# A change to a kernel

A Trainium2 kernel in raw Bass. Each change is traced through the code before it is run; then its result is given, and at the end why.

## The inputs

From the reference program:

~~~python
D_MODEL = 1024
BATCH = 1
SEQ = 512
DEPTH = 1
D_MIX = 2 * D_MODEL
SSD_INNER = D_MIX // 2
SSD_HEAD_DIM = 64
SSD_HEADS = SSD_INNER // SSD_HEAD_DIM
SSD_GROUPS = 2
SSD_HEADS_PER_GROUP = SSD_HEADS // SSD_GROUPS
SSD_STATE = 128
CONV_WIDTH = 4
CONV_DIM = SSD_INNER + 2 * SSD_GROUPS * SSD_STATE
CHUNK = 128
POOL_WINDOWS = (2, 4, 8, 16)
POOL_WIDTH = D_MIX - SSD_INNER
POOL_GROUP_DIM = POOL_WIDTH // len(POOL_WINDOWS)
IN_PROJ_DIM = SSD_INNER + CONV_DIM + SSD_HEADS + POOL_WIDTH
MEM_LEN = 256
XATTN_HEADS = 4
XATTN_HEAD_DIM = D_MODEL // XATTN_HEADS
D_FF = int(math.ceil((8 * D_MODEL / 3) / 256) * 256)
EPS = 1e-6
DEPTH_2 = 2
N_A_LAYERS = DEPTH_2 // 2
N_B_LAYERS = DEPTH_2 - N_A_LAYERS
HEAD_DIM = 64
SB_HEADS = D_MODEL // HEAD_DIM
NSA_HEADS = D_MODEL // HEAD_DIM
NSA_KV_GROUPS = 4
NSA_HPG = NSA_HEADS // NSA_KV_GROUPS
CMP_LEN = 32
CMP_STRIDE = 16
CMP_HIDDEN = 256
SEL_LEN = 64
SEL_TOPK = 16
WINDOW = 512
D_FF_2 = 4 * D_MODEL
ROPE_THETA = 500000.0
def setup_inputs(seed=0):
    out = dict(first_inputs(seed))
    for name, value in second_inputs(seed + 1).items():
        if name != "x":
            out[name + "_2"] = value
    return out
def setup_inputs(seed=0):
    import zlib
    import numpy as np
    out = dict(_drawn_inputs(seed))
    spreads = {}
    factors = {'conv_b': 2.851,
     'd_skip': 6.62,
     'ssd_norm': 4.462,
     'pool_scale': 4.826,
     'xattn_norm': 8.0,
     'mem_norm': 8.0,
     'ffn_norm': 4.197,
     'kv_norm_2': 8.0,
     'cmp_pos_2': 2.78,
     'nsa_gate_b_2': 7.194,
     'final_norm_2': 2.87}
    for name, (base, spread) in spreads.items():
        noise = np.random.default_rng([zlib.crc32(name.encode()), seed]).standard_normal(out[name].shape)
        drawn = base * np.exp(spread * noise) if base else spread * noise
        out[name] = __import__('jax').numpy.asarray(drawn.astype(out[name].dtype))
    for name, factor in factors.items():
        out[name] = (out[name] * factor).astype(out[name].dtype)
    return out
~~~

## The kernel

This version passes the check below. Parts that the changes do not touch are left out, as marked.

~~~python
import concourse.bass as bass
from concourse import mybir
import numpy as np
F = mybir.dt.float32
I32 = mybir.dt.int32
R = mybir.dt.float32r
BF = mybir.dt.bfloat16
ALU = mybir.AluOpType
ACT = mybir.ActivationFunctionType
AX = mybir.AxisListType
S, D, ML = 512, 1024, 256
NEG = -1.0e30
COLS = {}
# ... lines 14 to 32 left out
        at, w = CONST[name]
# ... lines 34 to 46 left out
        at = CONST["CNT"][0] + 16 * n
# ... lines 48 to 51 left out
        at = CONST["NEGM"][0] + 32 * b
# ... lines 53 to 69 left out
class Mark:
    def __init__(self, lane, sem, by=1):
        self.lane, self.sem, self.by, self.n, self.values, self.final = lane, sem, by, 0, {}, False
    def up(self, *key):
        self.n += self.by
        self.lane.last = (self.sem, self.n)
        if key:
            assert not self.final or self.values[key] == self.n, (self.sem.name, key)
            assert self.final or key not in self.values, (self.sem.name, key)
            self.values[key] = self.n
        return self.sem, self.by
    def name(self, *key):
        self.values[key] = self.n
    def at(self, *key):
        if not self.final:
            return self.sem, self.by
        return self.sem, self.values[key]
    def now(self):
        return self.sem, self.n
class Skipped:
    def then_inc(self, sem, by):
        return None
class Engine:
# ... lines 93 to 96 left out
    def wait_ge(self, sem, value):
        if self.seen.get(sem.name, 0) < value:
            self.seen[sem.name] = value
            if self.e is not None:
                self.e.wait_ge(sem, value)
# ... lines 102 to 121 left out
        self.copy = e.copy if e else self.skip
        self.dma_start = e.dma_start if e else self.skip
        self.preload_act_table_set = e.preload_act_table_set if e else self.skip
# ... lines 125 to 139 left out
    def next(self):
        b = self.bufs[self.i % len(self.bufs)]
        self.i += 1
        return b
class Pair:
    def __init__(self, hi, lo):
        self.hi, self.lo = hi, lo
def program(nc, A, cols_d, const_d, out_d):
    NR, NH = 5, 4
# ... lines 149 to 155 left out
    def sb(name, shape, dt=F):
        t = nc.alloc_sbuf_tensor_at(name, shape, dt, offset=base[0])
        base[0] += size(shape, dt)
        assert base[0] <= limit, (name, base[0], limit)
        return t
# ... lines 161 to 163 left out
        def sb(self, name, shape, dt=F):
            t = nc.alloc_sbuf_tensor_at(f"{self.tag}_{name}", shape, dt, offset=self.at)
            self.at += size(shape, dt)
            assert self.at <= limit, (name, self.at, limit)
            return t
    cols = sb("cols", [128, NCOLS])
    cst = sb("cst", [128, CONST["TRI"][0]])
    maskb = sb("maskb", [128, 4, 128], BF)
# ... lines 172 to 174 left out
    H = sb("H", [128, 8, S])
    RAW = [sb(f"raw{i}", [128, 1024]) for i in range(NR)]
    WH = [sb(f"wh{i}", [128, 1024], R) for i in range(NH)]
    WL = [sb(f"wl{i}", [128, 1024], R) for i in range(NH)]
    XAT = base[0]
    X = Pair(sb("XH", [128, 8, S], R), sb("XL", [128, 8, S], R))
# ... lines 181 to 184 left out
    tmp = Ring([Buf(sb(f"tmp{i}", [128, S])) for i in range(4)])
# ... lines 186 to 189 left out
    PS = [Buf(nc.alloc_psum_tensor(f"ps{i}", [128, 512], F)) for i in range(8)]
    psr = Ring(PS[0:7])
    NB = PS[7]
# ... lines 193 to 197 left out
    w_in = [mark(s_, f"weights_in_{i}", 16) for i in range(NR)]
    x_in = [mark(s_, f"x_in_{n}", 16) for n in range(4)]
# ... lines 200 to 203 left out
    w_hi, w_lo = mark(a_, "weights_hi"), mark(v_, "weights_lo")
    x_hi, x_lo = mark(a_, "x_hi"), mark(v_, "x_lo")
    h_new, v_made = mark(v_, "h_new"), mark(v_, "dve_made")
    a_made, g_made = mark(a_, "act_made"), mark(g_, "pool_made")
    act_squared = mark(a_, "act_squared")
    proj, turned = mark(pe_, "projected"), mark(pe_, "turned")
    summed, scored, mixed = mark(pe_, "summed"), mark(pe_, "scored"), mark(pe_, "mixed")
    def col(name, k, n=1, p=128):
        at, _ = COLS[name]
        return cols[0:p, at + k:at + k + n]
    def con(name, p0=0, p1=128, a=0, b=None):
        at, w = CONST[name]
        return cst[p0:p1, at + a:at + (w if b is None else b)]
    use = {}
    def plan(buf, ev, *freed):
        assert ev not in use, ev
        use[ev] = (buf.t, buf.freed)
        buf.freed = list(freed)
    def take(e, ev):
        t, freed = use[ev]
        for m, key in freed:
            e.wait_ge(*m.at(*key))
        return t
    def got(ev):
        return use[ev][0]
    def fence(e, stage):
        for lane in (pe_, v_, a_, g_):
            if lane.ends.get(stage) is not None:
                e.wait_ge(*lane.ends[stage])
    RW, RI, U, UI, plain_units = [], {}, [], {}, set()
    raw_done = {}
    def raw(name, ap):
        RI[name] = len(RW)
        RW.append(ap)
        return RI[name]
    def operand(name, kind, r, shape):
        UI[name] = len(U)
        U.append((kind, r, shape))
        return UI[name]
    def unit(name, ap, plain=False):
        r = raw(name, ap)
        q = operand(name, "unit", r, ap.shape[1:])
# ... lines 246 to 251 stand in the diff
        before = pairs_of.get("last")
        q0 = operand(name + ":22", "odd", b, [4, 128])
        q1 = operand(name + ":1", "unit", a, [8, 128])
        operand(name + ":12", "sum", (name, 0), [8, 128])
        operand(name + ":43", "sum", (name, 1), [8, 128])
        raw_done[b] = [(w_lo, (q0,)), (g_made, ("wsum", name, 1))]
        raw_done[a] = [(w_lo, (q1,)), (g_made, ("wsum", name, 1))]
        pairs_of[name] = (a, b, q0, before)
        pairs_of["last"] = name
    def wcols(w, c0, n=128, r0=0, r1=None):
# ... lines 262 to 269 stand in the diff
    def unit_out_pool(half):
        for o in range(4):
            unit(f"op{half}{o}", wcols(w_out, 256 * o, 256, 1024 + 512 * half, 1536 + 512 * half))
    for k in range(8, 12):
        unit(f"xbc{k}", wcols(w_in_, 1024 + 128 * k))
# ... lines 275 to 279 left out
    for k in range(8):
        unit(f"xbc{k}", wcols(w_in_, 1024 + 128 * k))
# ... lines 282 to 316 left out
        for kind, g, c in ffn_jobs(gated, groups):
# ... lines 318 to 347 left out
        kind, o = r // 2 % 2, r % 2
# ... lines 349 to 363 left out
    def shaped(t, i):
        k, n = U[i][2]
        return t[:, 0:k * n].rearrange("p (k n) -> p k n", k=k)
    def raw_tile(r):
        ap = RW[r]
        k, n = ap.shape[1:]
        return RAW[r % NR][:, 0:k * n].rearrange("p (k n) -> p k n", k=k)
    def wait_source(e, i):
        kind, r, _ = U[i]
        if kind == "sum":
            e.wait_ge(*g_made.at("wsum", *r))
        else:
            e.wait_ge(*w_in[r % NR].at(r))
    def source(i):
        kind, r, _ = U[i]
# ... lines 379 to 381 left out
    def sp_weight(e, r):
        if r >= NR:
            for m, key in raw_done[r - NR]:
                e.wait_ge(*m.at(*key))
        e.dma_start(raw_tile(r), RW[r]).then_inc(*w_in[r % NR].up(r))
    nexts = {}
    def act_weights(e, upto):
        for i in range(nexts["hi"], min(upto + 1, len(U))):
            nexts["hi"] = i + 1
            if i in plain_units:
                continue
            wait_source(e, i)
            if i >= NH:
                e.wait_ge(*proj.at("unit", i - NH))
            e.copy(shaped(WH[i % NH], i), source(i)).then_inc(*w_hi.up(i))
    def dve_weights(e, upto):
        for i in range(nexts["lo"], min(upto + 1, len(U))):
            nexts["lo"] = i + 1
            if i in plain_units:
                continue
            wait_source(e, i)
            e.wait_ge(*w_hi.at(i))
            e.tensor_tensor(shaped(WL[i % NH], i), source(i), shaped(WH[i % NH], i).bitcast(F),
                            ALU.subtract).then_inc(*w_lo.up(i))
    def pool_sums(e, name, turned):
        a, b, q0, before = pairs_of[name]
        ta, tb = raw_tile(a), raw_tile(b)
        e.wait_ge(*w_in[b % NR].at(b))
        if turned:
            e.wait_ge(*x_lo.at("t" + turned, 0))
        elif before:
            e.wait_ge(*w_lo.at(UI[before + ":12"]))
        e.tensor_tensor(SU[0][:, 0:4, :], tb[:, 0::2, :], tb[:, 1::2, :], ALU.add).then_inc(*g_made.up())
        e.wait_ge(*g_made.now())
        e.wait_ge(*w_in[a % NR].at(a))
        e.tensor_tensor(SU[0][:, 4:8, :], SU[0][:, 0:4, :], ta[:, 0::2, :], ALU.subtract).then_inc(
            *g_made.up("wsum", name, 0))
        if turned:
            e.wait_ge(*x_lo.at("t" + turned, 1))
        elif before:
            e.wait_ge(*w_lo.at(UI[before + ":43"]))
# ... lines 423 to 426 left out
    def mm(e, out, a, b, start, stop):
        return e.matmul(out, a, b, start=start, stop=stop, skip_group_check=True)
    def project(e, name, x, tag, out, key, nk=8, c=0, k0=0, n=S, m=128):
        i = UI[name]
        e.wait_ge(*w_lo.at(i))
        wh, wl = shaped(WH[i % NH], i), shaped(WL[i % NH], i)
# ... lines 433 to 441 left out
    def act_hi(e, x, tag, k, src, scale=None, n=S):
        if scale is None:
            e.copy(x.hi[:, k, 0:n], src).then_inc(*x_hi.up(tag, k))
        else:
            e.activation(x.hi[:, k, 0:n], src, ACT.Copy, scale=scale).then_inc(*x_hi.up(tag, k))
    def dve_lo(e, x, tag, k, src, scale=None, n=S):
        hi, lo = x.hi[:, k, 0:n], x.lo[:, k, 0:n]
        e.wait_ge(*x_hi.at(tag, k))
        if scale is None:
            e.tensor_tensor(lo, src, hi.bitcast(F), ALU.subtract).then_inc(*x_lo.up(tag, k))
        else:
            e.scalar_tensor_tensor(lo, src, scale, hi.bitcast(F), ALU.mult, ALU.subtract).then_inc(*x_lo.up(tag, k))
    def turns(e, out, blocks):
        for o, p, src, ident in blocks:
            f = e.transpose(out[0:p, o:o + src.shape[0]], src, ident)
        return f
# ... lines 458 to 485 left out
    def act_square(e, n, k, src):
        e.activation(square_of(e, n, k)[:, :], src, ACT.Square).then_inc(*act_squared.up(n, k))
    def pool_add(e, n, k, squared):
        if k and not lone(n, k):
# ... lines 490 to 494 left out
            e.tensor_tensor(a[:, :], a[:, :], got(("sq", n, k))[:, :], ALU.add).then_inc(*g_made.up("acc", n, k))
# ... lines 496 to 519 left out
    def dve_diag(e, n):
        d = take(e, ("diag", n))
        e.wait_ge(*v_made.at("inv", n))
        e.tensor_tensor(d[:, :].rearrange("p (i c) -> p i c", i=4), con("I").unsqueeze(1).to_broadcast([128, 4, 128]),
                        inv(n).unsqueeze(2).to_broadcast([128, 4, 128]), ALU.mult).then_inc(*v_made.up("diag", n))
# ... lines 525 to 530 left out
    def act_rs(e, n, readers):
        e.wait_ge(*mixed.at("spread", n))
        for m, key in readers:
            e.wait_ge(*m.at(*key))
        e.copy(rs[:, :], got(("spread", n))[:, :]).then_inc(*a_made.up("rs", n))
    def scaled(e, n, dst, bank, p=128):
        e.wait_ge(*a_made.at("rs", n))
        return e.tensor_tensor(dst, bank[0:p, :], rs[0:p, :], ALU.mult)
    def add_h(e, ver, was, o, src):
        e.wait_ge(*h_new.at(was, o))
        e.tensor_tensor(H[:, o, :], H[:, o, :], src, ALU.add).then_inc(*h_new.up(ver, o))
    xt = Phase(PH0, "p0").sb("xt", [128, 4, D])
# ... lines 543 to 547 left out
    def mask_of(name):
        at = CONST[name][0] - CONST["TRI"][0]
        return masks[:, at:at + 128]
    def h_x(k):
# ... lines 552 to 571 stand in the diff
                e.wait_ge(*a_made.at("xsq", i - 1))
            e.activation(xscr[:, :], xt[:, i, :], ACT.Square, accum_out=xsum[:, i:i + 1]).then_inc(*a_made.up("xsq", i))
    def sp_start(e, n):
        e.dma_start(xt[:, :, 256 * n:256 * n + 256], xv[:, :, 256 * n:256 * n + 256]).then_inc(*x_in[n].up(0))
# ... lines 576 to 602 stand in the diff
        e.wait_ge(*cst_in.at(0))
        e.tensor_copy(Ib[:, :], con("I"))
        for n, name in enumerate(("NEGT", "NEGC", "NEGS", "NEGM")):
            e.tensor_copy(maskb[:, n, :], mask_of(name))
# ... lines 607 to 610 left out
    ph = Phase(PH0, "mx")
# ... lines 612 to 623 left out
    pads = Ring([Buf(ph.sb(f"pad{i}", [128, 528])) for i in range(2)])
    dtt = ph.sb("dtt", [128, 10, 64])
    early = Phase(PH0 + 4 * 8 * S * 4, "mv")
    pads5 = Ring(pads.bufs + [Buf(early.sb(f"p{i}", [128, 528])) for i in range(3)])
    sums = Ring([Buf(early.sb(f"s{i}", [128, 528])) for i in range(4)])
# ... lines 629 to 635 stand in the diff
    JM += [("pool", g, m) for g in (2, 3) for m in range(2)]
    JM += [("xbc", 0), ("xbc", 1)]
    JM += [("op", 1, o, m) for o in range(4) for m in range(2)]
    JM += [("xbc", k) for k in range(2, 8)]
    JM += [("z", k) for k in range(8)]
    NM = len(JM) - 5
    LAG = 4
    NZ = {k: NM - 3 + k for k in range(8)}
    NOP = {half: max(n for n, j in enumerate(JM) if j[:2] == ("op", half)) for half in range(2)}
    NPOOL = max(n for n, j in enumerate(JM) if j[0] == "pool")
    def mix_unit(n):
        kind, *a = JM[n]
        return kind + "".join(str(i) for i in (a[:2] if kind == "op" else a[:1]))
    def plan_mix_evict(n):
        kind, *a = JM[n]
# ... lines 651 to 661 left out
    def plan_mix_late(n):
        kind, *a = JM[n]
        if kind == "dt":
            plan(NB, ("dtT",), (v_made, ("dt4",)))
        elif kind == "v":
            plan(tmp.next(), ("vo", n), (x_lo, ("dp", a[0])))
        elif kind == "xbc":
            k = a[0]
            freed = (v_made, ("xc", k)) if k < 8 else (v_made, ("btok", k - 8)) if k < 10 else (a_made, ("cb", k - 10))
            plan(psr.next(), ("turn", n), freed)
    def mix_bank_freed(n):
        kind, *a = JM[n]
        if kind == "pool":
            return x_lo, (f"yp{a[0] // 2}", 2 * (a[0] % 2) + a[1])
        if kind == "op":
            return h_new, (f"p{a[0]}", 2 * a[1] + a[2])
# ... lines 678 to 690 stand in the diff
            for b in late_at(n):
                plan_mix_late(b)
            if n == 23:
                plan(NB, ("dtsum",), (a_made, ("ed",)), (v_made, ("adiff",)))
            if n == 29:
                plan(NB, ("cpT",), (a_made, ("cp",)))
# ... lines 697 to 699 left out
        for cg in NCG[0:3]:
            plan(tmp.next(), ("xd", *cg), (mixed, ("state", *cg)))
        plan(psr.next(), ("mix", NM), mix_bank_freed(NM))
        for n, cg in enumerate(NCG):
            plan(psr.next(), ("state", *cg), (v_made, ("prev", *cg)))
# ... lines 705 to 732 left out
        tmp.i = 0
        plan_mix_out()
    def pe_mix_job(e, n):
        kind, *a = JM[n]
        t = take(e, ("mix", n))
        name, key = mix_unit(n), ("mix", n)
        if kind == "pool":
            g, m = a
            project(e, name, dp, "dp", t[:, :], key, nk=2, c=128 * m, k0=2 * g)
# ... lines 742 to 756 stand in the diff
            t = take(e, ("turn", n))
            e.wait_ge(*a_made.at("conv", k))
            if k >= 10:
# ... lines 760 to 764 left out
            else:
                src = bc[:, k - 8, :] if k >= 8 else xsf[:, k, :]
                f = turns(e, t, [(128 * c, 128, src[:, 128 * c:128 * c + 128], con("I")) for c in range(4)])
                f.then_inc(*turned.up("xbc", k))
# ... lines 769 to 772 left out
    def pe_head_a(e, h):
        t = take(e, ("hs", h))
        e.wait_ge(*a_made.at("cp"))
        mm(e, t[:, :], sel[:, 0, h:h + 1].to_broadcast([48, 128]), cp[:, :], True, False).then_inc(*scored.up("a", h))
# ... lines 777 to 784 left out
    def pe_head_b(e, h):
# ... lines 786 to 794 left out
            f = mm(e, out, xc[:, c, 64 * h:64 * h + 64], sg[:, 128 * c:128 * c + 128], c == 0, c == 0)
            if c:
                f = mm(e, out, prev[:, c - 1, 64 * h:64 * h + 64], eb[:, 128 * c:128 * c + 128], False, True)
# ... lines 798 to 805 stand in the diff
                pe_mix_late(e, b)
            if n == 23:
                t = take(e, ("dtsum",))
                e.wait_ge(*v_made.at("dt"))
                mm(e, t[:, 0:64], con("TU"), tcol(1), True, True).then_inc(*scored.up("acs"))
            if n == 25:
                t = got(("dtsum",))
                e.wait_ge(*v_made.at("acs"))
                mm(e, t[:, 64:128], con("LAST"), tcol(2), True, True).then_inc(*scored.up("last"))
            if n == 29:
# ... lines 816 to 819 left out
                f.then_inc(*turned.up("cp"))
# ... lines 821 to 847 left out
    def act_mix_late(e, n):
# ... lines 849 to 853 left out
        elif kind == "xbc" and a[0] >= 10:
            g = a[0] - 10
            e.wait_ge(*scored.at("cb", g))
            e.copy(cb[:, g, :], got(("turn", n))[:, :]).then_inc(*a_made.up("cb", g))
    def act_mix_tap(e, n):
        kind, *a = JM[n]
        if kind == "xbc":
            k = a[0]
            if k == 0:
                e.wait_ge(*proj.at("mix", NPOOL))
            o, t = take(e, ("co", n)), got(("pad", n))
            e.wait_ge(*v_made.at("scaled", n))
            e.activation(o[:, :], t[:, 13:525], ACT.Copy, scale=col("conv_w", k)).then_inc(*a_made.up("tap", k))
    def act_mix_evict(e, n):
# ... lines 868 to 874 left out
        elif kind == "pool":
            k = 2 * a[0] + a[1]
            e.wait_ge(*proj.at("mix", n))
            if k >= 4:
                e.wait_ge(*proj.at("mix", NOP[0]))
            act_hi(e, yp, f"yp{k // 4}", k % 4, got(("mix", n))[:, :], col("pool_scale", k))
        elif kind == "z":
            e.wait_ge(*v_made.at("scaled", n))
# ... lines 883 to 886 left out
    def act_mix(e):
        for n in range(NM):
            act_weights(e, UI[mix_unit(n)] + 2)
            for b in evicted_at(n):
                if n > 2:
                    act_mix_tap(e, b)
            if n == 0:
                e.wait_ge(*v_made.at("eps"))
# ... lines 895 to 901 stand in the diff
            for b in late_at(n):
                act_mix_late(e, b)
            if n == 18:
# ... lines 905 to 910 left out
            if n == 30:
                e.wait_ge(*turned.at("cp"))
                e.copy(cp[:, :], got(("cpT",))[0:48, :]).then_inc(*a_made.up("cp"))
        act_mix_evict(e, NM - 1)
        act_weights(e, UI[mix_unit(NM)] + 2)
# ... lines 916 to 920 left out
        for h in range(19):
# ... lines 922 to 932 left out
            if h == 16:
                for k in (6, 7):
                    e.wait_ge(*v_made.at("scaled", NZ[k]))
# ... lines 936 to 941 left out
    def act_y(e, j):
        e.wait_ge(*v_made.at("y", j))
        if j == 0:
            e.wait_ge(*proj.at("mix", NZ[7]))
        act_hi(e, X, "y", j, xsf[:, j, :], col("ssd_norm", j))
        act_square(e, "y", j, xsf[:, j, :])
    def dve_mix_evict(e, n):
        kind, *a = JM[n]
        if kind == "pool":
            return
        bank = got(("mix", n))
# ... lines 953 to 959 stand in the diff
        elif kind == "op":
            half, o, m = a
            o = 2 * o + m
            if half == 0:
                e.wait_ge(*h_x(o)[0].at(*h_x(o)[1]))
                e.tensor_tensor(H[:, o, :], H[:, o, :], bank[:, :], ALU.add).then_inc(*h_new.up("p0", o))
            else:
                add_h(e, "p1", "p0", o, bank[:, :])
        elif a[0] < 6:
            t = take(e, ("zt", n))
            scaled(e, "n1", t[:, :], bank).then_inc(*v_made.up("scaled", n))
        else:
            e.wait_ge(*g_made.at("vsum", 7))
            e.wait_ge(*v_made.at("pooled", 7))
            e.wait_ge(*v_made.at("conv", 11))
            e.wait_ge(*a_made.at("conv", 11))
            scaled(e, "n1", zt[:, a[0], :], bank).then_inc(*v_made.up("scaled", n))
    def dve_mix_conv(e, n):
        kind, *a = JM[n]
        if kind == "xbc":
            k = a[0]
            t, o = got(("pad", n)), got(("co", n))
            e.wait_ge(*v_made.at("scaled", n))
            e.wait_ge(*a_made.at("tap", k))
            for j in range(1, 4):
                f = e.scalar_tensor_tensor(o[:, :], t[:, 13 + j:525 + j], col("conv_w", 12 * j + k), o[:, :],
                                           ALU.mult, ALU.add)
                if j < 3:
                    f.then_inc(*v_made.up())
                    e.wait_ge(*v_made.now())
            f.then_inc(*v_made.up("conv", k))
        elif kind == "pool":
            k = 2 * a[0] + a[1]
            e.wait_ge(*proj.at("mix", n))
            dve_lo(e, yp, f"yp{k // 4}", k % 4, got(("mix", n))[:, :], col("pool_scale", k))
    def dve_step(e, part):
        if part == 0:
            e.wait_ge(*turned.at("dt"))
            bias = col("dt_bias", 0, 16).unsqueeze(1).to_broadcast([128, 4, 16])
            e.tensor_tensor(tv(4), got(("dtT",))[:, 0:64].rearrange("p (c h) -> p c h", c=4), bias,
                            ALU.add).then_inc(*v_made.up("dt4"))
        elif part == 1:
            e.wait_ge(*v_made.at("dt4"))
            e.wait_ge(*a_made.at("eabs"))
            e.tensor_scalar(tcol(6), tcol(5), 2.0, None, ALU.add).then_inc(*v_made.up())
            e.wait_ge(*v_made.now())
            e.reciprocal(tcol(6), tcol(6)).then_inc(*v_made.up())
            e.wait_ge(*v_made.now())
            e.tensor_tensor(tcol(5), tcol(5), tcol(6), ALU.mult).then_inc(*v_made.up())
            e.wait_ge(*v_made.now())
            e.tensor_tensor(tcol(6), tcol(5), tcol(5), ALU.mult).then_inc(*v_made.up())
            e.wait_ge(*v_made.now())
            e.tensor_scalar(tcol(7), tcol(6), 2.0 / 15, 2.0 / 13, ALU.mult, ALU.add).then_inc(*v_made.up("poly"))
        else:
            e.wait_ge(*v_made.at("poly"))
            for m in (11, 9, 7) if part == 2 else (5, 3, 1):
                e.tensor_tensor(tcol(7), tcol(7), tcol(6), ALU.mult).then_inc(*v_made.up())
                e.wait_ge(*v_made.now())
                e.tensor_scalar(tcol(7), tcol(7), 2.0 / m, None, ALU.add).then_inc(*v_made.up())
                e.wait_ge(*v_made.now())
            if part == 3:
                e.tensor_tensor(tcol(7), tcol(7), tcol(5), ALU.mult).then_inc(*v_made.up())
                e.wait_ge(*v_made.now())
                e.scalar_tensor_tensor(tcol(0), tcol(4), 0.0, tcol(7), ALU.max, ALU.add).then_inc(*v_made.up())
                e.wait_ge(*v_made.now())
# ... lines 1025 to 1027 left out
    def dve_mix_late(e, n):
        kind, *a = JM[n]
        if kind == "v":
            k = a[0]
            w = 2 << (k // 2)
            src, t = got(("vsum", k)), got(("pad", n))
            e.wait_ge(*g_made.at("vsum", k))
            at = CONST["CNT"][0] + 16 * (k // 2)
            e.tensor_tensor(src[:, 16:16 + w], src[:, 16:16 + w], cst[:, at:at + w], ALU.mult).then_inc(*v_made.up())
            e.wait_ge(*v_made.now())
# ... lines 1038 to 1042 left out
        elif kind == "xbc":
            k = a[0]
            t = got(("turn", n))
            if k < 8:
                e.wait_ge(*turned.at("xbc", k))
                e.wait_ge(*v_made.at("dt"))
                e.wait_ge(*proj.at("mix", NPOOL))
                src = t[:, :].rearrange("p (c j d) -> p c j d", c=4, j=2)
# ... lines 1051 to 1054 left out
            elif k < 10:
                g = k - 8
                e.wait_ge(*turned.at("xbc", k))
                e.tensor_copy(btok[:, :, g, :], t[:, :].rearrange("p (c n) -> p c n", c=4)).then_inc(
                    *v_made.up("btok", g))
    def dve_state(e, c, g):
# ... lines 1061 to 1065 left out
        if c == 0:
            e.wait_ge(*proj.at("mix", NOP[1]))
            e.tensor_copy(dst, bt[:, :]).then_inc(*v_made.up("prev", c, g))
        else:
# ... lines 1070 to 1074 left out
            e.wait_ge(*v_made.now())
            e.tensor_tensor(dst, dst, bt[:, :], ALU.add).then_inc(*v_made.up("prev", c, g))
    def dve_sum_parts(e):
        e.wait_ge(*v_made.at("acs"))
        e.tensor_copy(cpt[:, :, 0:16], tv(2)).then_inc(*v_made.up())
        for n in range(2):
            e.wait_ge(*v_made.now())
            e.tensor_tensor(tv(4), tv(2 + 2 * n), cpt[:, :, 16 * n:16 * n + 16], ALU.subtract).then_inc(*v_made.up())
            e.wait_ge(*v_made.now())
# ... lines 1084 to 1091 left out
    def dve_head_y(e, j):
# ... lines 1093 to 1095 left out
        e.scalar_tensor_tensor(y[:, :], xsf[:, j, :], col("d_skip", j), y[:, :], ALU.mult,
                               ALU.add).then_inc(*v_made.up("yd", j))
# ... lines 1098 to 1100 left out
    def dve_y(e, j):
        e.wait_ge(*v_made.at("y", j))
        dve_lo(e, X, "y", j, xsf[:, j, :], col("ssd_norm", j))
    def dve_mix(e):
        for b in pads5.bufs:
            f = e.memset(b.t[:, 0:16], 0.0)
        f.then_inc(*v_made.up("pads"))
        e.wait_ge(*v_made.at("pads"))
        e.tensor_tensor(sel[:, 0, :], con("I", 0, 48, 0, 16), con("I", 0, 48, 16, 32), ALU.add).then_inc(*v_made.up())
        e.wait_ge(*v_made.now())
# ... lines 1111 to 1126 stand in the diff
                dve_mix_late(e, b)
            if 18 <= n < 22:
                dve_step(e, n - 18)
            if n == 24:
# ... lines 1131 to 1151 left out
        for h in range(19):
            if h < 2:
                dve_weights(e, UI[mix_unit(NM + 3 + h)] + 2)
            if h in (1, 2):
                dve_mix_evict(e, NM + 2 + h)
# ... lines 1157 to 1161 left out
                dve_y(e, (h - 5) // 2)
        dve_y(e, 7)
        v_.end("heads")
        dve_mix_out(e)
# ... lines 1166 to 1173 stand in the diff
                d = halves[n % 2].t if n < k // 2 else take(e, ("vsum", k))
                lo = 2 * step - 1
                f = e.tensor_tensor(d[:, lo:528], src[:, lo:528], src[:, lo - step:528 - step], ALU.add)
                if n < k // 2:
                    f.then_inc(*g_made.up())
                    e.wait_ge(*g_made.now())
                else:
                    f.then_inc(*g_made.up("vsum", k))
                src, step = d, 2 * step
# ... lines 1183 to 1206 left out
    mst = Phase(PH0 + 92672, "mm").sb("mst", [128, 8])
    mt = Phase(PH0 + 4 * 8 * S * 4 + 8192, "mm").sb("mt", [128, 2, D])
# ... lines 1209 to 1227 left out
    def pe_mix_out(e):
        for o in range(8):
# ... lines 1230 to 1235 left out
            for k in CHUNKS[o]:
# ... lines 1237 to 1239 left out
                f.then_inc(*turned.up("mem", k))
        pe_.end("mix")
    def act_mix_out(e):
        fence(e, "heads")
        for o in range(8):
# ... lines 1245 to 1253 left out
            if o >= 1:
                e.wait_ge(*h_new.at("ms", o - 1))
# ... lines 1256 to 1268 left out
            for k in CHUNKS[o]:
                e.wait_ge(*turned.at("mem", k))
                act_hi(e, mp, "mem", k, got(("memT", k))[:, 0:ML], col("mem_norm", k), ML)
        e.wait_ge(*h_new.at("ms", 7))
# ... lines 1273 to 1275 left out
    def dve_out_add(e, o):
        t = take(e, ("mo", o))
        e.wait_ge(*proj.at("ms", o))
        scaled(e, "y", t[:, :], got(("ms", o))).then_inc(*v_made.up("ms", o))
        e.wait_ge(*v_made.at("ms", o))
        add_h(e, "ms", "p1", o, t[:, :])
    def dve_out_lo(e, o):
        e.wait_ge(*h_new.at("ms", o))
        dve_lo(e, XB, "xa", o, H[:, o, :], col("xattn_norm", o))
    def dve_mix_out(e):
        fence(e, "heads")
        for o in range(8):
# ... lines 1288 to 1296 left out
            if o == 2:
                e.wait_ge(*a_made.at("memsq", 1, 1))
                m2 = mst[:, 0:4].rearrange("p (i j) -> p i j", j=2)
                e.tensor_tensor(mst[:, 4:6], m2[:, :, 0], m2[:, :, 1], ALU.add).then_inc(*v_made.up("memsum"))
# ... lines 1301 to 1312 left out
    ph = Phase(PH0 + 2 * 4 * 8 * S + 2 * 4 * 8 * ML, "xa")
# ... lines 1314 to 1322 left out
    def pe_tokens(e, tag, units, x, xtag, width, nt, k2, between={}):
        banks = [take(e, ("tok", tag, t)) for t in range(nt)]
        k = 0
        for n, name in enumerate(units):
            i = UI[name]
            e.wait_ge(*w_lo.at(i))
            wh, wl = shaped(WH[i % NH], i), shaped(WL[i % NH], i)
# ... lines 1330 to 1346 left out
    def act_tokens(e, tag, dst, width, nt, scale=None):
        for t in range(nt):
            e.wait_ge(*proj.at("tok", tag, t))
            src = got(("tok", tag, t))[:, 0:width]
            if scale is None:
                e.copy(dst(t), src).then_inc(*a_made.up("tok", tag, t))
# ... lines 1353 to 1398 left out
    def pe_xattn_q(e, n):
# ... lines 1400 to 1405 left out
        wh, wl = shaped(WH[i % NH], i), shaped(WL[i % NH], i)
# ... lines 1407 to 1414 left out
    def pe_xattn_out(e, o, k0, k1):
# ... lines 1416 to 1418 left out
        wh, wl = shaped(WH[i % NH], i), shaped(WL[i % NH], i)
# ... lines 1420 to 1610 left out
                e.tensor_tensor(lo, got(("xt", b))[:, 0:256].rearrange("p (j t) -> p j t", j=2), hi.bitcast(F),
                                ALU.subtract).then_inc(*x_lo.up("xpt", b))
# ... lines 1613 to 1664 left out
        e.tensor_tensor(t[3], b2[0], t[1], ALU.subtract).then_inc(*g_made.up("turned", tag, j))
# ... lines 1666 to 1672 left out
    class Ffn:
# ... lines 1674 to 1710 left out
                    plan(tiles.next(), (self.tag, "up", c + m), (x_lo, (f"{self.tag}{g}", c + m - self.c0(g))))
# ... lines 1712 to 1714 left out
        def plan(self, late):
            for n, (kind, g, c) in enumerate(self.jobs):
                if self.paired(n):
                    plan(psr.next(), (self.tag, "A", n), (v_made, (self.tag, "sum_b", n)))
                    plan(psr.next(), (self.tag, "C", n), (v_made, (self.tag, "sum_a", n)))
                else:
                    freed = (h_new, (f"{self.tag}{g}", c)) if kind == "down" else (v_made, (self.tag, n))
                    plan(psr.next(), (self.tag, n), freed)
                if n == 1:
                    plan_spread(self.norm)
                if n >= 1:
                    self.plan_evict(n - 1)
                if late and n >= 3 and self.jobs[n - 3][:2] == ("down", self.last):
                    late(self.jobs[n - 3][2])
            if late:
                for k in (5, 6, 7):
                    late(k)
        def product(self, e, n, part, q, w, out, x, first):
            e.wait_ge(*w_lo.at(q))
            wh, wl = shaped(WH[q % NH], q), shaped(WL[q % NH], q)
# ... lines 1735 to 1837 left out
        def act(self, e, before, after, late=None):
# ... lines 1839 to 1923 left out
        def dve(self, e, before, after, late=None):
# ... lines 1925 to 1988 left out
    ph = Phase(XAT, "st")
# ... lines 1990 to 1992 left out
    ph = Phase(PH0 + 32768, "st")
# ... lines 1994 to 2003 left out
    after = [(mixed, ("spread", "one"))]
# ... lines 2005 to 2060 left out
    def pe_stick_qk(e, n):
# ... lines 2062 to 2068 left out
        wh, wl = shaped(WH[i % NH], i), shaped(WL[i % NH], i)
# ... lines 2070 to 2077 left out
    def pe_stick_project(e, o, k0, k1):
# ... lines 2079 to 2081 left out
        wh, wl = shaped(WH[i % NH], i), shaped(WL[i % NH], i)
# ... lines 2083 to 2133 left out
    def pe_first_qk(e):
        banks = [take(e, ("sqk", o)) for o in QK[0:2]]
        for k in range(8):
            e.wait_ge(*x_lo.at("st", k))
            xh, xl = XB.hi[:, k, :], XB.lo[:, k, :]
            for n, o in enumerate(QK[0:2]):
                i = UI[f"sq{o}"]
                e.wait_ge(*w_lo.at(i))
                wh, wl = shaped(WH[i % NH], i), shaped(WL[i % NH], i)
# ... lines 2143 to 2257 left out
        hi, lo = got(("Lh", n)), take(e, ("Ll", n))
# ... lines 2259 to 2268 left out
        hi, lo = sum_parts(n)
# ... lines 2270 to 2278 left out
        hi, lo = got(("Lh", n - 1))[:, :, last], got(("Ll", n - 1))[:, :, last]
# ... lines 2280 to 2293 left out
    def dve_stick(e):
# ... lines 2295 to 2336 left out
        def add(o):
# ... lines 2338 to 2379 left out
    ph = Phase(PH0 + 8 * S * 8, "ns")
# ... lines 2381 to 2383 left out
    ph = Phase(pkl.at, "ns")
# ... lines 2385 to 2510 left out
    def sp_swap(e, key):
        src, made = rotate_src(key)
# ... lines 2513 to 2558 left out
        cc, at = c // 4, 32 * (c % 4)
# ... lines 2560 to 2581 left out
        c, i, kind = NS[n]
# ... lines 2583 to 2586 left out
        k, at = kd[kind], slice(128 * i, 128 * i + 128)
# ... lines 2588 to 2602 left out
        c, kind = G // 2, G % 2
# ... lines 2604 to 2618 left out
    def pe_nsa_tokens(e, kind, half):
# ... lines 2620 to 2622 left out
        wh, wl = shaped(WH[i % NH], i), shaped(WL[i % NH], i)
# ... lines 2624 to 2636 left out
    def pe_last_query(e, half):
# ... lines 2638 to 2640 left out
        wh, wl = shaped(WH[i % NH], i), shaped(WL[i % NH], i)
# ... lines 2642 to 2678 left out
    def pe_nsa(e):
# ... lines 2680 to 2703 left out
        t, src = take(e, ("ngT",)), got(("ng",))
# ... lines 2705 to 2850 left out
        c, i, kind = NS[n]
        w, at = got(("nm", n)), 16 * (1 + kind) + 2 * c
# ... lines 2853 to 2868 left out
    def dve_nsa(e):
# ... lines 2870 to 2872 left out
        def leave(n):
            bank = got(("nkv", n))
# ... lines 2875 to 2943 left out
        e.tensor_tensor(gat[:, :, :], got(("ngT",))[:, 0:192].rearrange("p (i c) -> p i c", i=4),
                        col("gate_b", 0, 48).unsqueeze(1).to_broadcast([128, 4, 48]), ALU.add).then_inc(
# ... lines 2946 to 2948 left out
        for n in range(NN + 9):
# ... lines 2950 to 2953 left out
            if n == 0:
                e.wait_ge(*a_made.at("gate"))
                e.tensor_scalar(gat[:, :, :], gat[:, :, :], 1.0, None, ALU.add).then_inc(*v_made.up())
                e.wait_ge(*v_made.now())
# ... lines 2958 to 2972 left out
            if n in TURN_AT:
                cc = TURN_AT[n]
                e.wait_ge(*turned.at("cp", 1, cc))
# ... lines 2976 to 2983 left out
        def add(o):
# ... lines 2985 to 2989 left out
        def low(o):
            e.wait_ge(*h_new.at("ns", o))
# ... lines 2992 to 3004 left out
        for kind, o in NK:
# ... lines 3006 to 3027 left out
    def act_last(e, k):
        e.activation(hg[:, k, :], H[:, k, :], ACT.Copy, scale=col("final", k)).then_inc(*a_made.up("hg", k))
# ... lines 3030 to 3032 left out
    def pe_late(e, k):
        t = take(e, ("ht", k))
        e.wait_ge(*a_made.at("hg", k))
        turns(e, t, [(128 * i, 128, hg[:, k, 128 * i:128 * i + 128], con("I")) for i in range(4)]).then_inc(
            *turned.up("h", k))
    def act_late(e, k):
        if k % 2 == 0:
            e.wait_ge(*turned.at("h", k))
            e.copy(ot[:, :, 128 * k:128 * k + 128], got(("ht", k))[:, :].rearrange("p (i c) -> p i c", i=4)).then_inc(
                *a_made.up("ht", k))
    def dve_late(e, k):
        if k % 2:
            e.wait_ge(*turned.at("h", k))
# ... lines 3046 to 3118 left out
        fm.pool(e, "ns")
        pool_nsa(e)
        fn.pool(e, "end")
    SWAP_AT = {RI[kv_unit(r + 1)] + 2 + NR: ("k", *NK[r]) for r in range(4)}
# ... lines 3123 to 3132 stand in the diff
                e.dma_start(mt[:, :, :], A["mem"][0].rearrange("(i p) d -> p i d", p=128)).then_inc(*mem_in.up(0))
            if i == RI["nc0"] + 2 + NR:
                sp_nsa(e)
            if i in SWAP_AT:
                sp_swap(e, SWAP_AT[i])
            sp_weight(e, i)
        sp_final(e)
    for _ in range(2):
# ... lines 3141 to 3147 left out
    with nc.Block() as block:
        @block.tensor
        def _(e):
            tensor_program(Tensor(e))
        @block.vector
        def _(e):
            vector_program(Vector(e))
        @block.scalar
        def _(e):
            scalar_program(Scalar(e))
        @block.gpsimd
        def _(e):
            pool_program(Pool(e))
        @block.sync
        def _(e):
# ... lines 3163 to 3169 left out
        at, w = COLS[name]
# ... lines 3171 to 3198 left out
~~~

## The check

Each version is built for the chip and then run in the instruction-level simulator with its race detector on. The run must end, and the outputs must be finite and agree with the reference within bounds. A version can fail by a data race, a semaphore race, a deadlock, NaN or inf, wrong values, a read of memory that it has not written, or a refusal by the build. The simulator fills memory that was never written with NaN and refuses most reads of bytes that still belong to an earlier tile.

## Change 1, to the kernel above

~~~diff
--- before.py
+++ after.py
@@ -246,6 +246,7 @@
         if plain:
             plain_units.add(q)
         raw_done[r] = [(proj, ("unit", q))] if plain else [(w_lo, (q,))]
+        return r
     pairs_of = {}
     def unit_pair(name, ap0, ap1):
         b, a = raw(name + "b", ap1), raw(name + "a", ap0)
@@ -262,8 +263,9 @@
         v = w[r0:(r1 if r1 is not None else w.shape[0]), :].rearrange("(k p) n -> p k n", p=128)
         return v[:, :, c0:c0 + n]
     w_in_, w_out = A["w_in"][0], A["w_out_mix"][0]
-    unit("dt", wcols(w_in_, 2560))
     for k in range(8):
+        if k == 3:
+            raw_done[unit("dt", wcols(w_in_, 2560, 32), plain=True)] = [(v_made, ("dtw",))]
         unit(f"v{k}", wcols(w_in_, 2576 + 128 * k))
     def unit_pool(g):
         unit(f"pool{g}", wcols(A["pool_w"][0, g], 0, 256))
@@ -552,20 +554,27 @@
         return (a_made, ("hx", k)) if k % 2 else (h_new, ("x", k))
     def plan_start():
         for k in range(8):
-            plan(psr.next(), ("x", k), h_x(k))
+            plan(psr.next() if k < 7 else NB, ("x", k), h_x(k), (x_lo, ("mix", k)))
+    def act_keep(e, k):
+        e.wait_ge(*x_lo.at("mix", k))
+        e.copy(H[:, k, :], got(("x", k))[:, :]).then_inc(*a_made.up("hx", k))
+    def dve_keep(e, k):
+        e.tensor_copy(H[:, k, :], got(("x", k))[:, :]).then_inc(*h_new.up("x", k))
     def act_start(e):
         e.dma_start(cst[:, 0:128], const_d[:, 0:128]).then_inc(*eye_in.up(0))
         e.dma_start(cols[:, :], cols_d).then_inc(*cols_in.up(0))
+        e.preload_act_table_set("sqrt_and_others")
+        act_weights(e, 0)
         e.wait_ge(*cols_in.at(0))
         for k in range(8):
-            if k % 2 == 0:
-                e.wait_ge(*turned.at("x", k + 1))
-                e.copy(H[:, k + 1, :], got(("x", k + 1))[:, :]).then_inc(*a_made.up("hx", k + 1))
-            e.wait_ge(*h_x(k)[0].at(*h_x(k)[1]))
-            act_hi(e, X, "mix", k, H[:, k, :], col("mix_norm", k))
+            e.wait_ge(*turned.at("x", k))
+            act_hi(e, X, "mix", k, got(("x", k))[:, :], col("mix_norm", k))
             if k == 3:
-                act_weights(e, 0)
+                act_keep(e, 1)
         act_weights(e, 1)
+        for k in (3, 5, 7):
+            act_keep(e, k)
+        act_weights(e, 2)
         for i in range(4):
             e.wait_ge(*x_in[3].at(0))
             if i:
@@ -576,27 +585,54 @@
     def sp_constants(e):
         e.dma_start(cst[:, 128:], const_d[:, 128:CONST["TRI"][0]]).then_inc(*cst_in.up(0))
         e.dma_start(masks[:, :], const_d[:, CONST["TRI"][0]:CONST["RC"][0]]).then_inc(*masks_in.up(0))
+    def pe_start_turn(e, k):
+        t = take(e, ("x", k))
+        e.wait_ge(*x_in[k // 2].at(0))
+        f = turns(e, t, [(128 * i, 128, xt[:, i, 128 * k:128 * k + 128], con("I")) for i in range(4)])
+        f.then_inc(*turned.up("x", k))
+    def pe_start_piece(e, k):
+        i = UI["v0"]
+        t = got(("mix", 0)) if k else take(e, ("mix", 0))
+        e.wait_ge(*w_lo.at(i))
+        e.wait_ge(*x_lo.at("mix", k))
+        wh, wl = shaped(WH[i % NH], i), shaped(WL[i % NH], i)
+        mm(e, t[:, :], wh[:, k, :], X.hi[:, k, :], k == 0, False)
+        mm(e, t[:, :], wh[:, k, :], X.lo[:, k, :], False, False)
+        f = mm(e, t[:, :], wl[:, k, :], X.hi[:, k, :], False, k == 7)
+        if k == 7:
+            f.then_inc(*proj.up("mix", 0))
+            if not proj.final:
+                proj.name("unit", i)
     def pe_start(e):
+        e.wait_ge(*v_made.at("awake"))
+        for _ in range(14):
+            mm(e, NB.t[:, :], maskb[:, 0, :], maskb[:, :, :], True, True)
         e.wait_ge(*eye_in.at(0))
-        for k in range(8):
-            t = take(e, ("x", k))
-            e.wait_ge(*x_in[k // 2].at(0))
-            f = turns(e, t, [(128 * i, 128, xt[:, i, 128 * k:128 * k + 128], con("I")) for i in range(4)])
-            f.then_inc(*turned.up("x", k))
+        for k in range(4):
+            pe_start_turn(e, k)
+        pe_start_piece(e, 0)
+        pe_start_piece(e, 1)
+        pe_start_turn(e, 4)
+        pe_start_turn(e, 5)
+        pe_start_piece(e, 2)
+        pe_start_turn(e, 6)
+        pe_start_turn(e, 7)
+        for k in range(3, 8):
+            pe_start_piece(e, k)
     def dve_start(e):
+        e.memset(maskb[:, :, :], 0.0).then_inc(*v_made.up("awake"))
         e.memset(small[:, 0:1], 1e-6)
         e.memset(small[:, 1:2], 1e-5)
         e.memset(small[:, 2:3], 1.0).then_inc(*v_made.up("eps"))
+        dve_weights(e, 0)
         e.wait_ge(*cols_in.at(0))
         for k in range(8):
-            for c in {0: (0, 2), 2: (4,), 4: (6,)}.get(k, ()):
-                e.wait_ge(*turned.at("x", c))
-                e.tensor_copy(H[:, c, :], got(("x", c))[:, :]).then_inc(*h_new.up("x", c))
-            if k == 4:
-                dve_weights(e, 0)
-            e.wait_ge(*h_x(k)[0].at(*h_x(k)[1]))
-            dve_lo(e, X, "mix", k, H[:, k, :], col("mix_norm", k))
+            dve_lo(e, X, "mix", k, got(("x", k))[:, :], col("mix_norm", k))
+            if k == 0:
+                dve_keep(e, 0)
         dve_weights(e, 1)
+        for k in (2, 4, 6):
+            dve_keep(e, k)
         dve_weights(e, 2)
         e.wait_ge(*eye_in.at(0))
         e.wait_ge(*masks_in.at(0))
@@ -629,7 +665,8 @@
     halves = [Buf(ph.sb(f"ps{i}", [128, 528])) for i in range(2)]
     cp, cpt = ph.sb("cp", [48, S], BF), ph.sb("cpt", [128, 4, 48], BF)
     sel = ph.sb("sel", [48, 2, 16], BF)
-    JM = [("dt",)] + [("v", k) for k in range(8)]
+    dsel = ph.sb("dsel", [128, 16])
+    JM = [("v", k) for k in range(3)] + [("dt",)] + [("v", k) for k in range(3, 8)]
     JM += [("xbc", 8), ("xbc", 9), ("pool", 0, 0), ("pool", 0, 1)]
     JM += [("xbc", 10), ("pool", 1, 0), ("pool", 1, 1), ("xbc", 11)]
     JM += [("op", 0, o, m) for o in range(4) for m in range(2)]
@@ -678,13 +715,15 @@
         return v_made, ("scaled", n)
     NCG = [(c, g) for g in range(2) for c in range(3)]
     def evicted_at(n):
-        return range(0) if n < 2 else range(2) if n == 2 else (n - 1,)
+        return range(0) if n < 3 else range(3) if n == 3 else (n - 1,)
     def late_at(n):
         return [j for j in range(n) if n - j == (3 if JM[j][0] == "v" else LAG)]
     def plan_mix():
         for n in range(NM):
             plan(psr.next(), ("mix", n), mix_bank_freed(n))
-            if n == 1:
+            if n == 0:
+                plan(tmp.next(), ("dtw",), (proj, ("mix", JM.index(("dt",)))))
+            if n == 2:
                 plan_spread("n1")
             for b in evicted_at(n):
                 plan_mix_evict(b)
@@ -742,15 +781,35 @@
         elif kind == "op":
             half, o, m = a
             project(e, name, yp, f"yp{half}", t[:, :], key, nk=4, c=128 * m)
+        elif kind == "dt":
+            w = step_weights()
+            e.wait_ge(*v_made.at("dtw"))
+            for k in range(8):
+                e.wait_ge(*h_x(k)[0].at(*h_x(k)[1]))
+            for k in range(8):
+                r = 32 * (k % 4)
+                f = mm(e, t[r:r + 32, :], w[:, k, :], H[:, k, :], k < 4, k >= 4)
+            f.then_inc(*proj.up(*key))
+            if not proj.final:
+                proj.name("unit", UI["dt"])
         else:
             project(e, name, X, "mix", t[:, :], key)
+    def step_weights():
+        return got(("dtw",))[:, 0:256].rearrange("p (k n) -> p k n", k=8)
+    def dve_step_weights(e):
+        r = RI["dt"]
+        take(e, ("dtw",))
+        e.wait_ge(*w_in[r % NR].at(r))
+        e.tensor_tensor(step_weights(), raw_tile(r), col("mix_norm", 0, 8).unsqueeze(2).to_broadcast([128, 8, 32]),
+                        ALU.mult).then_inc(*v_made.up("dtw"))
     def pe_mix_late(e, n):
         kind, *a = JM[n]
         if kind == "dt":
             t = take(e, ("dtT",))
             e.wait_ge(*v_made.at("scaled", n))
             src = got(("dts",))
-            f = turns(e, t, [(16 * i, 128, src[0:16, 128 * i:128 * i + 128], con("I", 0, 16, 0, 16)) for i in range(4)])
+            for i in range(4):
+                f = mm(e, t[:, 16 * i:16 * i + 16], src[:, 128 * i:128 * i + 128], dsel[:, :], True, True)
             f.then_inc(*turned.up("dt"))
         elif kind == "xbc":
             k = a[0]
@@ -798,8 +857,9 @@
         f.then_inc(*mixed.up("y", h))
     def pe_mix(e):
         for n in range(NM):
-            pe_mix_job(e, n)
-            if n == 1:
+            if n:
+                pe_mix_job(e, n)
+            if n == 2:
                 e.wait_ge(*cst_in.at(0))
                 pe_spread(e, "n1")
             for b in late_at(n):
@@ -895,7 +955,7 @@
                 e.wait_ge(*a_made.at("xsq", 3))
                 e.activation(std("n1"), xsum, ACT.Sqrt, bias=EPS[1e-6], scale=1.0 / 1024).then_inc(
                     *a_made.up("root", "n1"))
-            if n == 2:
+            if n == 3:
                 act_rs(e, "n1", [])
             for b in evicted_at(n):
                 act_mix_evict(e, b)
@@ -953,7 +1013,7 @@
         e.wait_ge(*proj.at("mix", n))
         if kind == "dt":
             t = take(e, ("dts",))
-            scaled(e, "n1", t[0:16, :], bank, 16).then_inc(*v_made.up("scaled", n))
+            scaled(e, "n1", t[:, :], bank).then_inc(*v_made.up("scaled", n))
         elif kind in ("v", "xbc"):
             t = take(e, ("pad", n))
             scaled(e, "n1", t[:, 16:528], bank).then_inc(*v_made.up("scaled", n))
@@ -1111,16 +1171,22 @@
         e.tensor_tensor(sel[:, 0, :], sel[:, 0, :], con("I", 0, 48, 32, 48), ALU.add).then_inc(*v_made.up())
         e.wait_ge(*v_made.now())
         e.tensor_scalar(sel[:, 1, :], sel[:, 0, :], -1.0, None, ALU.mult).then_inc(*v_made.up("sel"))
+        e.tensor_tensor(dsel[:, :], con("I", a=0, b=16), con("I", a=32, b=48), ALU.add).then_inc(*v_made.up())
+        for a in (64, 96):
+            e.wait_ge(*v_made.now())
+            e.tensor_tensor(dsel[:, :], dsel[:, :], con("I", a=a, b=a + 16), ALU.add).then_inc(*v_made.up())
         for n in range(NM):
             if n > 2:
-                dve_mix_evict(e, n - 1)
+                dve_mix_evict(e, n - 1 if n > 3 else 0)
             dve_weights(e, UI[mix_unit(n)] + 2)
+            if n == 0:
+                dve_step_weights(e)
             if n == 1:
                 dve_inv(e, "n1")
                 dve_diag(e, "n1")
-            if n == 2:
-                dve_mix_evict(e, 0)
+            if n == 3:
                 dve_mix_evict(e, 1)
+                dve_mix_evict(e, 2)
             for b in evicted_at(n):
                 dve_mix_conv(e, b)
             for b in late_at(n):
@@ -1166,8 +1232,9 @@
     def pool_mix(e):
         e.wait_ge(*v_made.at("pads"))
         for k in range(8):
-            src, step = got(("pad", k + 1)), 1
-            e.wait_ge(*v_made.at("scaled", k + 1))
+            n_v = JM.index(("v", k))
+            src, step = got(("pad", n_v)), 1
+            e.wait_ge(*v_made.at("scaled", n_v))
             if k:
                 e.wait_ge(*g_made.at("vsum", k - 1))
             for n in range(k // 2 + 1):
@@ -3123,10 +3190,11 @@
     SWAP_AT.update({RI[f"nq{o + 1}" if o < 6 else "ng"] + 2 + NR: ("q", o) for o in range(7)})
     SWAP_AT[RI["nq7"] + 3 + NR] = ("q", 7)
     def sync_program(e):
+        sp_weight(e, 0)
         for n in range(4):
             sp_start(e, n)
-        for i in range(len(RW)):
-            if i == 2:
+        for i in range(1, len(RW)):
+            if i == 4:
                 sp_constants(e)
             if i == RI["z7"] + 3 + NR:
                 e.wait_ge(*v_made.at("y", 7))
~~~

### Trace

1. Hunks in order.
 - `unit` returns its raw index. `dt` becomes raw 3 and unit 3, shape [128,8,32], plain, with `raw_done[3] = [(v_made, ("dtw",))]`.
 - Start: x7's bank becomes `NB`. `act_hi` and `dve_lo` read PSUM, and `act_keep`/`dve_keep` fill `H`. The ACT table is preloaded and weights 0 to 2 come earlier.
 - PE start: 14 warm-up matmuls into `NB`, then transposes mixed with eight pieces of job v0. `maskb` gets a memset first.
 - `dsel` [128,16] is new. `JM` is v0, v1, v2, dt, v3 to v7. Eviction starts at n=3 and the spread moves to n=2. `dtw` takes a `tmp` slot.
 - The dt job is eight fp32 matmuls into four quadrants. Its late step is four matmuls against `dsel`, and `scaled` covers 128 rows.
 - DVE, Pool and SP loops are renumbered.

2. Is raw slot 3 recycled safely? `sp_weight(0)` goes first, then x, then 1, 2, 3, with constants before 4. Raw 8 reuses slot 3 and waits `v_made` "dtw", which `dve_step_weights` raises after reading `raw_tile(3)`. Its read waits `w_in[3]` at 16. ACT and the low-part loop skip unit 3 through `plain_units`, so nobody else waits on 16. The assignment to `raw_done[unit(...)]` runs after `unit` stored its default, so the override stands.

3. Unit numbering: `WH` slot 3 is unused by unit 3. Unit 7 waits `proj.at("unit", 3)`, which the dt job names with `proj.name("unit", UI["dt"])`. Unit 4 waits unit 0, which `pe_start_piece` names at k=7. Both names are set only in the dry pass and kept afterward. `proj` is raised for mix 0, 1, 2, 3 in PE order, and `pe_mix` skips job 0 through `if n:`.

4. Start banks. x0 to x6 take `psr` banks 0 to 6, x7 takes `NB`; mix 0 wraps to bank 0. `pe_start_piece(e, 0)` takes it after `h_new` x0 and `x_lo` mix 0. `dve_keep(0)` runs right after `dve_lo(0)`, which waited `x_hi` mix 0. So the ACT read, both DVE reads and then the PE write are ordered.

5. Can ACT and DVE meet in one x bank? ACT reads bank k after `turned`, and DVE reads it after `x_hi`. For odd k the second ACT read is preceded by `e.wait_ge(*x_lo.at("mix", k))`. For even k the second read is on DVE, after ACT's only read. Each pair is ordered, and `dve_keep` without its own wait inherits `turned` through `x_hi`.

6. Does the start deadlock? PE: turns 0 to 3, pieces 0 and 1, turns 4 and 5, piece 2, turns 6 and 7, pieces 3 to 7. Piece 0 needs `w_lo` 0 (raw 0 is first on SP; ACT and DVE convert it before their x loops), `x_lo` 0 and `h_new` x0; none depends on turn 4. ACT at k=3 waits `x_lo` mix 1, which needs turn 1. ACT at k=4 needs turn 4, which follows piece 1. There is no cycle.

7. Accumulation in bank 0: only piece 0's first matmul has start. Transposes in between write banks 4 to 6 and `NB`, so their clears do not touch bank 0.

8. Warm-up: `maskb` is memset with "awake", and PE waits on it. Later `tensor_copy(maskb...)` could overwrite while PE reads; DVE has by then passed `x_hi`, hence `turned`, raised by PE after the warm-up matmuls, which complete in program order by the Trainium skill's TensorE page. That orders memset against copy as well. `NB` then gets x7's transposes on the same engine. `plan_spread("n1")` inherits frees `h_x(7)` and `x_lo` mix 7.

9. `H` for dt: PE waits `h_x(k)` for all eight. ACT writes 3, 5, 7 after `act_weights(1)`; DVE writes 2, 4, 6 after its weights 1. Later `op` half 0 adds to `H` only after `proj` of its own later job, which covers the dt reads.

10. dt arithmetic: k and k+4 share partitions 32*(k%4). Starts at k<4 each name one quadrant; the PSUM page gives the zero region as bank times written quadrants, so quadrant 0's bits survive k=1. Output [32,512] fp32 fills one bank, and starts 0, 32, 64, 96 are legal column tiles. `dtw` equals weight times `mix_norm`, matching raw `H`. Columns 16 to 31 are the first v columns: finite, and multiplied by zero in `dsel`, which has ones at p = j, 32+j, 64+j, 96+j. The late matmul gives [128,16] per block, the sum of four partials, transposed. Four starts in one bank hurt nothing because each is a complete product.

11. `dsel` is written before any eviction, with `v_made.now()` between updates; its last increment precedes "scaled" for n=3, which PE awaits. `I` was fenced by `eye_in` in `dve_start`. Its 64 bytes follow `sel`; exact totals are in left-out lines, so no sum can be formed.

12. `tmp` slots: dtw 0; `diag` at n=2 slot 1; vo0 at n=3 slot 2; dts at n=4 slot 3; vo1 slot 0, freed by `proj` mix 3; vo2 at n=5 slot 1, freed by the spread. This count assumes the left-out eviction plan takes only dts. The former `t[0:16, :]` slice suggests a full-height buffer for dts, but its plan line is left out. If it is a `tmp`, [128,512] suffices.

13. Middle loop, n=3: DVE evicts 0 (`n - 1 if n > 3 else 0`), then 1 and 2; `evicted_at(3)` is range(3). Eviction needs `rs`, from ACT at n=3, after weights up to 5. Those need `proj` units 0 and 1, and raw 5 freed by `w_lo` 0. The spread follows PE job 2, which needs `w_lo` 2 from the start; `diag` comes at DVE n=1. At n=4 DVE evicts dt, and PE's dt job needed only `dtw` from DVE n=0. No wait closes a loop.

14. The late step of dt is at n=7; `NB` is freed by `rs`. `dve_step(0)` is at n=18 and `dtsum` at 23, still later. Pool uses `JM.index(("v", k))`, so pads follow the move: v3 is 4. Last evictions keep `n - 1`, and NM is unchanged since JM's length is.

15. Forecast: no fault was found on the printed lines. The riskiest new access is the partitioned dt accumulation with raw `H`; the `h_x` waits and per-quadrant starts close it. The remaining risk is in left-out buffer lines and operand checks.

Verdict before the run: it passes the check (chance of passing: 80 in 100).

### Result

The version passed the check. It also gave the right result on a Trainium2 chip.

## Why change 1 passed

A near version failed with a data race:

~~~text
PsumBankConflict: PSUM bank conflict (core 0): DVE READ(ps1) and the earlier Activation READ(ps1) both use PSUM bank 1, partitions 0-31, and nothing orders them: the earlier instruction is Activation instruction #6 and engine DVE is only synchronized with Activation instructions through #5.
Prior Instruction I-19286 : ACT TensorCopy out=[dt.float32@H_55_set+512:[[4096, 128], [1, 512]]] in=[dt.float32@ps1_set:[[512, 128], [1, 512]]]  update:S[act_made]++1
[cut]
~~~

From that version to this one:

~~~diff
--- before.py
+++ after.py
@@ -557,4 +557,5 @@
             plan(psr.next() if k < 7 else NB, ("x", k), h_x(k), (x_lo, ("mix", k)))
     def act_keep(e, k):
+        e.wait_ge(*x_lo.at("mix", k))
         e.copy(H[:, k, :], got(("x", k))[:, :]).then_inc(*a_made.up("hx", k))
     def dve_keep(e, k):
@@ -569,5 +570,5 @@
             e.wait_ge(*turned.at("x", k))
             act_hi(e, X, "mix", k, got(("x", k))[:, :], col("mix_norm", k))
-            if k == 1:
+            if k == 3:
                 act_keep(e, 1)
         act_weights(e, 1)
~~~

The easiest place to break is the start, where ACT and DVE now both read the same PSUM bank: `act_hi` and `dve_lo` take `got(("x", k))`, and the keeps read that bank again to fill `H`.

For odd k the second ACT read is `act_keep`. DVE's `dve_lo` waits only `x_hi.at(tag, k)`, which the earlier `act_hi` raises, so that wait cannot order it against the later copy. The line that does is `e.wait_ge(*x_lo.at("mix", k))` in `act_keep`: the copy starts after DVE's read of the bank. For even k the extra reader is `dve_keep`, behind ACT's only read through `x_hi`.

The near version lacks that line and calls `act_keep(e, 1)` at `if k == 1:`. Its message names the ACT copy into `H` at +512, which is `H[:, 1, :]`, and a DVE read of `ps1`, likely `dve_lo` for k=1; DVE is synchronized only through Activation instruction #5, likely the `act_hi` of k=1. The move to `if k == 3:` alone would add no ordering (not run).

The deciding rule is in the message and on the Trainium skill's PSUM page: two engines on one bank and quadrant at once conflict even when both only read.

The trace in hindsight. The forecast was right. Step 5 decided it: it names the two readers of each x bank and the `x_lo` wait that separates them for odd k, and the near version's run confirms that this wait is needed. Step 6 shows that the same wait closes no cycle for k=1: `x_lo` there needs no turn after turn 1. Step 15 ranks the dt accumulation as riskiest, while the near run points to the x banks. Step 8's frees for the spread, step 11's space, step 12's plan for `dts` and step 14's freeing of `NB` rested on left-out lines; the pass settles these for the checker. The correct chip result agrees with the separate-quadrant accumulation of step 10.

To carry over. When a change makes two engines read one PSUM bank directly, check every pair of their reads for a wait, including a second read that one engine adds later; the semaphore from its first read does not cover the second.
